# A change to a kernel

A Trainium2 kernel in Tile. Each change is traced through the code before it is run; then its result is given, and at the end why.

## The inputs

From the reference program:

~~~python
D_MODEL = 1024
BATCH = 1
SEQ = 1024
DEPTH = 1
GLA_HEADS = 4
GLA_DK = D_MODEL // 2 // GLA_HEADS
GLA_DV = D_MODEL // GLA_HEADS
GLA_RANK = 16
GLA_GATE_NORM = 16.0
GDN_HEADS = 8
GDN_DK = D_MODEL // GDN_HEADS
GDN_DV = D_MODEL // GDN_HEADS
CONV_K = 4
CHUNK = 64
D_FF = 4 * D_MODEL
EPS = 1e-6
GLA_QK = GLA_HEADS * GLA_DK
GLA_V = GLA_HEADS * GLA_DV
GDN_QK = GDN_HEADS * GDN_DK
GDN_V = GDN_HEADS * GDN_DV
GDN_CONV_DIM = 2 * GDN_QK + GDN_V
IN_WIDTHS = (GLA_QK, GLA_QK, GLA_V, GLA_V, GLA_RANK,
             GDN_CONV_DIM, GDN_V, GDN_HEADS, GDN_HEADS,
             D_MODEL, D_MODEL)
IN_DIM = 2 * GLA_QK + 2 * GLA_V + GLA_RANK + GDN_CONV_DIM + GDN_V + 2 * GDN_HEADS + 2 * D_MODEL
kernel_name = 'hybrid_gla_gdn_gated_merge_block'
_drawn_inputs = setup_inputs
def setup_inputs(seed: int = 0) -> dict:
    key = jax.random.key(seed)
    ks = jax.random.split(key, 24)
    L, D = DEPTH, D_MODEL
    f32 = jnp.float32
    def nrm(k, shape, scale):
        return jax.random.normal(k, shape, f32) * scale
    def gain(k, n):
        return 1.0 + 0.02 * jax.random.normal(k, (L, n), f32)
    dt = jnp.exp(jax.random.uniform(ks[13], (L, GDN_HEADS), f32, np.log(1e-3), np.log(1e-1)))
    return {
        'x': jax.random.normal(ks[0], (BATCH, SEQ, D), f32),
        'c': jax.random.normal(ks[1], (BATCH, D), f32),
        'ada_w': nrm(ks[2], (L, D, 6 * D), D ** -0.5),
        'ada_b': nrm(ks[3], (L, 6 * D), 0.02),
        'pre_mix_w': gain(ks[4], D),
        'post_mix_w': gain(ks[5], D),
        'pre_mlp_w': gain(ks[6], D),
        'post_mlp_w': gain(ks[7], D),
        'w_in': nrm(ks[8], (L, D, IN_DIM), D ** -0.5),
        'gla_w_lr': nrm(ks[9], (L, GLA_RANK, GLA_QK), GLA_RANK ** -0.5),
        'gla_b_lr': nrm(ks[10], (L, GLA_QK), 0.1),
        'gla_onorm_w': gain(ks[11], GLA_DV),
        'gdn_conv_w': nrm(ks[12], (L, CONV_K, GDN_CONV_DIM), CONV_K ** -0.5),
        'gdn_a_log': jnp.log(jax.random.uniform(ks[14], (L, GDN_HEADS), f32, 1.0, 16.0)),
        'gdn_dt_bias': dt + jnp.log(-jnp.expm1(-dt)),
        'gdn_onorm_w': gain(ks[15], GDN_DV),
        'w_branch_gla': nrm(ks[16], (L, GLA_V, D), GLA_V ** -0.5),
        'w_branch_gdn': nrm(ks[17], (L, GDN_V, D), GDN_V ** -0.5),
        'w_out': nrm(ks[18], (L, D, D), D ** -0.5),
        'mlp_w1': nrm(ks[19], (L, D, D_FF), D ** -0.5),
        'mlp_w2': nrm(ks[20], (L, D_FF, D), D_FF ** -0.5),
    }
def setup_inputs(seed=0):
    import zlib
    import numpy as np
    out = dict(_drawn_inputs(seed))
    spreads = {}
    factors = {'pre_mix_w': 3.241,
     'post_mix_w': 4.996,
     'pre_mlp_w': 19.06,
     'post_mlp_w': 24.034,
     'gla_onorm_w': 31.208,
     'gdn_onorm_w': 32.409,
     'gla_b_lr': 3.012}
    for name, (base, spread) in spreads.items():
        noise = np.random.default_rng([zlib.crc32(name.encode()), seed]).standard_normal(out[name].shape)
        drawn = base * np.exp(spread * noise) if base else spread * noise
        out[name] = __import__('jax').numpy.asarray(drawn.astype(out[name].dtype))
    for name, factor in factors.items():
        out[name] = (out[name] * factor).astype(out[name].dtype)
    return out
~~~

## The kernel

This version passes the check below. Parts that the changes do not touch are left out, as marked.

~~~python
from contextlib import ExitStack, nullcontext
import concourse.bass as bass
import concourse.tile as tile
from concourse import mybir
from concourse.masks import make_identity
from concourse._compat import with_exitstack
F32 = mybir.dt.float32
F32R = mybir.dt.float32r
I32 = mybir.dt.int32
U32 = mybir.dt.uint32
AF = mybir.ActivationFunctionType
ALU = mybir.AluOpType
# ... lines 13 to 21 left out
class InOrder:
    def __init__(self, tc, engine):
        self.tc, self.engine, self.strict, self.last, self.recent = tc, engine, False, None, None
    def __getattr__(self, name):
        fn = getattr(self.engine, name)
# ... lines 27 to 37 left out
def block_kernel(ctx: ExitStack, tc: tile.TileContext, x, c, ada_w, ada_b, pre_mix_w, post_mix_w,
                 pre_mlp_w, post_mlp_w, w_in, gla_w_lr, gla_b_lr, gla_onorm_w, gdn_conv_w, gdn_a_log,
                 gdn_dt_bias, gdn_onorm_w, w_branch_gla, w_branch_gdn, w_out, mlp_w1, mlp_w2, out, dbg=None):
# ... lines 41 to 43 left out
    w_out, mlp_w1, mlp_w2, out = w_out[0], mlp_w1[0], mlp_w2[0], out[0]
    cp = ctx.enter_context(tc.tile_pool(name="cp", bufs=1))
    sm = ctx.enter_context(tc.tile_pool(name="sm", bufs=3))
    w4 = ctx.enter_context(tc.tile_pool(name="w4", bufs=1))
# ... lines 48 to 51 left out
    V, A, G, T = engines = [InOrder(tc, e) for e in (nc.vector, nc.scalar, nc.gpsimd, nc.tensor)]
# ... lines 53 to 58 left out
    def t4(shape=(128, 1024), dt=F32, p="t", tag="w4"):
        return w4.tile(list(shape), dt, tag=tag, name=nm(p), bufs=tag_bufs[tag])
    def pmt():
        return pm.tile([128, 1024], F32, tag="pm", name=nm("pm"))
    def pat(shape=(128, 512)):
        return pa.tile(list(shape), F32, tag="pa", name=nm("pa"))
# ... lines 65 to 91 left out
        A.activation(t, ps, AF.Tanh, scale=0.5)
# ... lines 93 to 96 left out
        A.activation(dst, src, AF.Tanh, scale=0.5)
# ... lines 98 to 118 left out
    ident = cp.tile([128, 128], F32, name="ident")
# ... lines 120 to 154 left out
        for kp in range(4):
# ... lines 156 to 173 left out
        A.activation(xT[i], xs[i], AF.Square, accum_out=ssq[:, i:i + 1])
# ... lines 175 to 227 left out
        for _ in range(n):
            T.transpose(ap, ident, ident)
    cols, ps, ps2 = pat(), pmt(), pmt()
# ... lines 231 to 265 left out
    ps, ps2 = pmt(), pmt()
# ... lines 267 to 292 left out
    def at(dt, fn):
        agenda.append((clock[0] + dt, len(agenda) + uid[0] * 100000, fn))
        agenda.sort(key=lambda e: e[:2])
        uid[0] += 1
    def run_due():
        while agenda and agenda[0][0] <= clock[0]:
            fn = agenda.pop(0)[2]
# ... lines 300 to 377 left out
        ps = pmt()
# ... lines 379 to 383 left out
        for _ in range(n):
# ... lines 385 to 441 left out
        for hf in range(2):
# ... lines 443 to 523 left out
                V.tensor_copy(dst, z["ps"][:, i * 64:(i + 1) * 64])
            dump("beta", beta)
            dump("gc", gc)
        for t, fn in ((3, g3), (4, g4), (5, g5), (6, g6), (8, g8), (9, g9), (10, g10), (12, g12), (13, g13),
                      (24, lambda: G.dma_start(decB, dec_d.partition_broadcast(128)))):
# ... lines 529 to 539 left out
        for t, fn in ((32, lr_high), (40, lr_low), (48, wlr_split)):
# ... lines 541 to 549 left out
        A.activation(y, ps, AF.Copy, scale=ccol[:, 3 * 24 + 8 + h:3 * 24 + 8 + h + 1])
# ... lines 551 to 570 left out
    def token_sums(sq, dst, dt, add=0.0):
# ... lines 572 to 592 left out
        G.affine_select(out=r3(Dk[h]), in_=r3(Dk[h]), compare_op=ALU.is_ge, fill=-1e30, base=0,
                        pattern=[[0, 8], [1, 128]], channel_multiplier=-1)
    def key_head(h, k, on, tr, sq, ex, gram, times_):
# ... lines 596 to 600 left out
        def squares(hf):
            if not hf:
                z["tok"] = t4(p="ktok")
            pt = z.pop(hf)
# ... lines 605 to 632 left out
        for hf in range(2):
# ... lines 634 to 653 left out
        ps = pat()
# ... lines 655 to 731 left out
    def gdn_head(h, then=None):
        begin = clock[0]
        def on(t, fn):
            at(begin + t - clock[0], fn)
# ... lines 736 to 766 left out
        def conv_silu(ps, ct, t, late=0):
# ... lines 768 to 788 left out
        def att(hf):
            if not hf:
                z["att"] = t4(p="attT")
            pt = pat()
            for i in range(4):
                sl = slice((hf * 4 + i) * 128, (hf * 4 + i + 1) * 128)
# ... lines 795 to 832 left out
        def c0(t):
            sl = slice(t * 128, (t + 1) * 128)
# ... lines 835 to 847 left out
        def c2(t):
            sl = slice(t * 128, (t + 1) * 128)
# ... lines 850 to 879 left out
        def scale():
            V.tensor_tensor(r3(c["ob"]), r3(c["ob"]), colb(c["rf"], 8), ALU.mult)
        def fin(hf):
            pt, h_ = pat(), slice(hf * 512, (hf + 1) * 512)
# ... lines 884 to 936 left out
    def gla_head(hh):
# ... lines 938 to 953 left out
        def scores(hf):
            pt = pat()
# ... lines 956 to 975 left out
        def ktr(hf):
            pt = pat()
# ... lines 978 to 1009 left out
        def state(t):
            st, sl = c["st"], slice(t * 128, (t + 1) * 128)
# ... lines 1012 to 1021 left out
        def step(t):
            sl = slice(t * 128, (t + 1) * 128)
# ... lines 1024 to 1052 left out
        def fin(ft, g, half):
            if not half:
                c["pt"] = t4((128, 512), p="obT")
            pt = c["pt"]
# ... lines 1057 to 1064 left out
        def fin_pe(ft, g):
            pt, s_ = pat(), sg[ft][:, g * 512:(g + 1) * 512]
# ... lines 1067 to 1079 left out
    def branch_gate():
        for j, ps in enumerate(dense_n(8, h_rhs)):
            s_ = t4(p="sig")
            A.activation(s_, ps, AF.Tanh, scale=0.5)
# ... lines 1084 to 1086 left out
    ADA = ((2048, 16, 72, None), (3072, 24, None, sh2), (4096, 32, None, am2), (5120, 40, 80, None))
    adat = {}
    def ada_rest(n):
        i, k = divmod(n, 8)
        raw = t4(p="araw", tag="sl")
# ... lines 1092 to 1103 left out
    def ada_total(i):
        _, b0, w0, dst = ADA[i]
# ... lines 1106 to 1112 left out
        def total():
            z["ps"] = pat()
            T.matmul(z["ps"][:, 0:32], quad.rearrange("p a b -> p (a b)"), r, start=True, stop=True)
        def columns():
            o = small(8, "gcol", 1) if dst is None else dst
            for c in range(4):
                q = slice(32 * c, 32 * c + 32)
                V.tensor_tensor(o[q], z["ps"][q, 0:32].rearrange("p (t c) -> p c t", c=4)[:, c], bias[q], ALU.add)
            if dst is None:
                V.tensor_tensor(o, o, vcol[:, w0:w0 + 8], ALU.mult)
                at(10, lambda: ada_row(i, o))
            elif dst is am2:
# ... lines 1125 to 1129 left out
    def ada_row(i, g):
        ps, row = pat(), sm.tile([128, 256], F32, tag="gst", name=nm("grow"), bufs=3)[:, 0:128]
        T.transpose(ps[0:8, 0:128], g, ident)
# ... lines 1133 to 1138 left out
        G.affine_select(out=causal, in_=causal, compare_op=ALU.is_ge, fill=0.0, base=0,
                        pattern=[[1, 128]], channel_multiplier=-1)
# ... lines 1141 to 1146 left out
    def on(t, fn):
        at(begin + t - clock[0], fn)
# ... lines 1149 to 1155 left out
    for h, ps in enumerate(dense_n(6, h_rhs), 2):
# ... lines 1157 to 1175 left out
    for j, _ in enumerate(branch_gate()):
# ... lines 1177 to 1193 left out
    sub, add, mul = ALU.subtract, ALU.add, ALU.mult
    HALF = (slice(0, 512), slice(512, 1024))
    FULL = slice(0, 1024)
    def tt(E, o, a, b, op):
        return E.tensor_tensor(o, a, b, op)
    def pair_tile(p, tag="w4", dt=F32):
        return t4((128, 2, 512), dt, p, tag)
# ... lines 1201 to 1203 left out
    def st(t, fn):
        at(stage0[0] + t - clock[0], fn)
    z_ = [[None] * 4 for _ in range(2)]
    class Branch:
# ... lines 1208 to 1210 left out
        def load_x(self, key, tag="w4"):
            ka, tb = key
            self.x[key] = []
            for kp in range(2):
                t = pair_tile("xq", tag)
                DMA.dma_start(t, self.o_d[2 * ka + kp][:, :, HALF[tb]].rearrange("f p q -> p f q"))
# ... lines 1217 to 1221 left out
        def load_w(self, key, ring=False):
            if ring:
                r_ = rp.tile([128, 4, 512], F32, tag="raw", name=nm("raw"))
                ka, cb = key
                DMA.dma_start(r_, self.w[ka * 512:(ka + 1) * 512, HALF[cb]].rearrange("(k p) c -> p k c", p=128))
                self.q[key] = [r_[:, :, h * 256:(h + 1) * 256] for h in range(2)]
            else:
                self.q[key] = [t4((128, 4, 256), p="wq") for _ in range(2)]
                for h in range(2):
                    DMA.dma_start(self.q[key][h], self.src(key, h))
        def add_w(self, key, other):
            for h in range(2):
                G.dma_start(self.q[key][h], self.src(other, h), accum_op=ALU.add)
# ... lines 1235 to 1238 left out
        def x_cast(self, p, key, kp):
            o = self.xo[p, kp] = [pair_tile("oH", dt=F32R), pair_tile("oL", dt=F32R)]
            A.copy(o[0], self.x[key][kp])
        def x_low(self, p, key, kp):
            H, L = self.xo[p, kp]
            tt(V, L, self.x[key][kp], H.bitcast(F32), sub)
        def w_cast(self, p, key, h):
            o = self.wo[p, h] = [t4((128, 4, 256), F32R, "wB", "wt") for _ in range(2)]
            A.copy(o[0], self.q[key][h])
        def w_low(self, p, key, h):
            H, L = self.wo[p, h]
            tt(V, L, self.q[key][h], H.bitcast(F32), sub)
        def x_t2(self, kp):
            t = self.x.setdefault("t2", [None, None])
            t[kp] = pair_tile("xq")
            tt(V, t[kp], self.x[Q22][kp], self.x[Q12][kp], sub)
        def w_neg(self, p, key, h):
            H, L = self.wo[p, h]
            A.activation(L, H.bitcast(F32), AF.Copy, scale=-1.0)
            G.dma_start(L, self.src(key, h), accum_op=ALU.add)
        def load_s(self, cb, tb, h):
            s_ = self.s[cb, tb, h] = pair_tile("sl", "sl")
            DMA.dma_start(s_, sig_d[self.i][2 * cb + h][:, :, HALF[tb]].rearrange("f p q -> p f q"))
        def product(self, p, ps, start):
            for j in range(4):
                for k in range(4):
# ... lines 1265 to 1267 left out
                    o = ps[j // 2][:, HALF[j % 2]]
# ... lines 1269 to 1273 left out
    def r2(ps):
        return ps.rearrange("p (a b) -> p a b", a=2)
# ... lines 1276 to 1282 left out
    def rows_of(r, gated=True):
        for kp in range(2):
            r += [(25 + kp, "x_sum", Q21, Q21, "t2", kp),
                  (26 + kp, "x_cast", "P4", Q21, kp), (27 + kp, "x_low", "P4", Q21, kp),
                  (33 + kp, "x_cast", "P5", Q12, kp), (34 + kp, "x_low", "P5", Q12, kp),
                  (41 + kp, "x_cast", "P3", Q22, kp), (42 + kp, "x_low", "P3", Q22, kp)]
        for h in range(2):
            r += [(32 + 2 * h, "w_cast", "P5", A21, h), (36 + 2 * h, "w_low", "P5", A21, h),
                  (38 + 4 * h, "w_cast", "P3", A12, h), (44 + 3 * h, "w_low", "P3", A12, h)]
# ... lines 1292 to 1294 left out
        return sorted(r, key=lambda e: e[0])
    def split_raw(r, p, key, c0, c1, dma=True, lag=2):
        for h, c_ in ((0, c0), (1, c1)):
            r += [(c_, "w_cast", p, key, h), (c_ + (1 if dma else lag), "w_neg" if dma else "w_low", p, key, h)]
    def gla_plan():
# ... lines 1300 to 1302 left out
        split_raw(r, "P2", A12, -10, -7)
        split_raw(r, "P1", A11, -3, 1)
        split_raw(r, "P4", A22, 22, 25, False, 4)
        for kp in range(2):
            r += [(-6 + kp, "x_cast", "P2", Q21, kp), (-5 + kp, "x_low", "P2", Q21, kp),
                  (-1 + kp, "x_cast", "P1", Q11, kp), (kp, "x_low", "P1", Q11, kp),
                  (1 + kp, "x_sum", Q12, Q12, Q11, kp), (3 + kp, "x_t2", kp), (5 + kp, "x_sum", Q11, "t2", Q11, kp),
                  (8 + kp, "x_cast", "P6", "t2", kp), (9 + kp, "x_low", "P6", "t2", kp),
                  (8 + 2 * kp, "w_sum", A11, A21, A11, kp), (10 + kp, "w_cast", "P6", A11, kp), (12 + kp, "w_low", "P6", A11, kp),
                  (14 + kp, "w_sum", A12, A12, A11, kp), (15 + kp, "w_sum", A11, A22, A11, kp),
                  (17 + kp, "x_cast", "P7", Q11, kp), (18 + kp, "x_low", "P7", Q11, kp),
                  (19 + kp, "w_cast", "P7", A11, kp), (20 + kp, "w_low", "P7", A11, kp)]
        return rows_of(r)
    def next_plan(gated):
        r = [(-28, "load_w", A11, True), (-26, "load_x", Q12), (-24, "load_x", Q11), (-20, "load_w", A12), (-17, "load_x", Q21),
             (-18, "load_w", A21), (-12, "load_x", Q22), (-10, "add_w", A21, A22), (-7, "load_w", A22, True)]
        split_raw(r, "P2", A12, -11, -7)
        split_raw(r, "P1", A11, -3, 1)
        split_raw(r, "P4", A22, 21, 25, False)
        for kp in range(2):
            r += [(-18 + kp, "x_sum", Q12, Q12, Q11, kp),
                  (-7 + kp, "x_cast", "P2", Q21, kp), (-6 + kp, "x_low", "P2", Q21, kp),
                  (-4 + 2 * kp, "x_t2", kp),
                  (1 + kp, "x_cast", "P1", Q11, kp), (2 + kp, "x_low", "P1", Q11, kp),
                  (4 + kp, "w_sum", A11, A21, A11, kp), (6 + kp, "x_sum", Q11, "t2", Q11, kp),
                  (9 + kp, "x_cast", "P6", "t2", kp), (10 + kp, "x_low", "P6", "t2", kp),
                  (18 + kp, "x_cast", "P7", Q11, kp), (19 + kp, "x_low", "P7", Q11, kp),
                  (9 + kp, "w_cast", "P6", A11, kp), (12 + 2 * kp, "w_low", "P6", A11, kp),
                  (15 + kp, "w_sum", A12, A12, A11, kp), (18 + kp, "w_sum", A11, A22, A11, kp),
                  (19 + kp, "w_cast", "P7", A11, kp), (21 + 2 * kp, "w_low", "P7", A11, kp)]
# ... lines 1333 to 1335 left out
    def gla_read(p, ps, h):
        pv, u = r2(ps[h]), ga.u
        if p in ("P2", "P6", "P7"):
            y = u[p, h] = pair_tile("U", "hd" if p == "P2" else "w4")
            A.copy(y, pv)
            return
        cb, tb = {"P1": (0, 0), "P4": (1, 0), "P5": (1, 1), "P3": (0, 1)}[p]
        s_ = ga.s.pop((cb, tb, h))
        if p == "P4":
            y = pair_tile("z")
            V.scalar_tensor_tensor(y, s_, 1.0, pv, add, mul)
        else:
            y = u[{"P1": "P2", "P5": "P7", "P3": "P6"}[p], h]
            tt(V, y, pv, y, add)
            V.scalar_tensor_tensor(y, s_, 1.0, y, add, mul)
        z_[tb][2 * cb + h] = y
    def md_read(p, ps, h):
        pv, u = r2(ps[h]), md.u
        if p in ("P2", "P6", "P7"):
            y = u[p, h] = pair_tile("U", {"P2": "hd", "P6": "sl", "P7": "w4"}[p])
            A.copy(y, pv)
            return
        cb, tb = {"P1": (0, 0), "P4": (1, 0), "P5": (1, 1), "P3": (0, 1)}[p]
        if p == "P4":
            y = pair_tile("U", "hd")
            A.activation(y, pv, AF.Tanh, scale=0.5)
        else:
            y = u.pop(({"P1": "P2", "P5": "P7", "P3": "P6"}[p], h))
            tt(V, y, pv, y, add)
            at(1, lambda: A.activation(y, y, AF.Tanh, scale=0.5))
        at(3, lambda: DMA.dma_start(sig_d[1][2 * cb + h][:, :, HALF[tb]].rearrange("f p q -> p f q"), y))
    def z_add(tb, kp, y):
        tt(V, zf(tb, kp), zf(tb, kp), y, add)
    def gdn_read(p, ps, h):
        pv, u = r2(ps[h]), gd.u
        if p in ("P2", "P6", "P7"):
            y = u[p, h] = pair_tile("U", "hd" if p == "P2" else "w4")
            A.copy(y, pv)
        elif p == "P1":
            y = u["P2", h]
            tt(V, y, pv, y, add)
            V.scalar_tensor_tensor(y, gd.s.pop((0, 0, h)), 1.0, y, add, mul)
            at(9 - 2 * h, lambda: z_add(0, h, y))
        elif p == "P4":
            s_ = gd.s.pop((1, 0, h))
            V.scalar_tensor_tensor(s_, s_, 1.0, pv, add, mul)
            z_add(0, 2 + h, s_)
        else:
            cb = int(p == "P5")
            y = u["P7" if cb else "P6", h]
            tt(V, y, pv, y, add)
            V.scalar_tensor_tensor(y, gd.s.pop((cb, 1, h)), 1.0, y, add, mul)
            z_add(1, 2 * cb + h, y)
            for i in range(2):
                dump("mT", zf(1, 2 * cb + h)[:, i], lambda t, i=i: t[(4 * cb + 2 * h + i) * 128:(4 * cb + 2 * h + i + 1) * 128, HALF[1]])
    def branch(b, read):
        ps = None
        for p in ORDER:
            start = p in ("P2", "P1", "P5")
            if start:
                ps = [pmt(), pmt()]
# ... lines 1397 to 1399 left out
    wx, ww, bq = {}, {}, {}
    B11, B12, B21, B22 = (0, 0), (0, 1), (1, 0), (1, 1)
    def wo_ring(kp):
        raw = rp.tile([128, 2, 1024], F32, tag="raw", name=nm("raw"))
        DMA.dma_start(raw, w_out[kp * 256:(kp + 1) * 256, :].rearrange("(k p) c -> p k c", p=128))
        bq[B11, kp], bq[B12, kp] = raw[:, :, HALF[0]], raw[:, :, HALF[1]]
    def wo_quad(key, kp, tag):
        t = bq[key, kp] = pair_tile("wq", tag)
        DMA.dma_start(t, w_out[512 + kp * 256:768 + kp * 256, HALF[key[1]]].rearrange("(k p) c -> p k c", p=128))
    def b_sum(o, a, b, kp):
        if (o, kp) not in bq:
            bq[o, kp] = pair_tile("wq")
        tt(V, bq[o, kp], bq[a, kp], bq[b, kp], sub)
    sumx = [None, None]
    def aq(key, kp):
        return sumx[kp] if key == "s1" else z_[key[0]][2 * key[1] + kp]
    def a_sum(o, a, b, kp, op=sub):
        if o == "s1":
            sumx[kp] = pair_tile("xq")
        tt(V, aq(o, kp), aq(a, kp), aq(b, kp), op)
    def a_cast(p, key, kp):
        wx[p, kp] = [pair_tile("mH", dt=F32R), pair_tile("mL", dt=F32R)]
        A.copy(wx[p, kp][0], aq(key, kp))
    def a_low(p, key, kp):
        tt(V, wx[p, kp][1], aq(key, kp), wx[p, kp][0].bitcast(F32), sub)
# ... lines 1425 to 1430 stand in the diff
    def out_plan():
# ... lines 1432 to 1447 stand in the diff
                  (25 + kp, b_cast, "P3", B22, kp), (26 + kp, b_low, "P3", B22, kp),
# ... lines 1449 to 1455 stand in the diff
        for j in range(4):
            c_ = slice(j * 128, j * 128 + 128)
            for k in range(4):
                (xH, xL), (wH, wL) = wx[p, k // 2], ww[p, k // 2]
                mmc(ps[j], xH[:, k % 2, c_], wH[:, k % 2], start and k == 0, False, not start)
                mmc(ps[j], xH[:, k % 2, c_], wL[:, k % 2], False, False, not start)
                mmc(ps[j], xL[:, k % 2, c_], wH[:, k % 2], False, k == 3, not start)
                if k % 2:
                    tick()
# ... lines 1465 to 1476 left out
    ORDER = ("P2", "P1", "P6", "P7", "P4", "P5", "P3")
# ... lines 1478 to 1480 left out
    gw1 = t4(p="gw1", tag="hd")
    st(G0 + 52, lambda: DMA.dma_start(gw1, gw_d[0].partition_broadcast(128)))
# ... lines 1483 to 1486 left out
    F = [[None] * 4 for _ in range(2)]
    ops = {}
    def split_op(key, src, kps=(0, 1), tag="w4"):
        for kp in kps:
            H, L = ops[key, kp] = [pair_tile("o" + key, tag, F32R) for _ in range(2)]
            A.copy(H, src[kp])
            tt(V, L, src[kp], H.bitcast(F32), sub)
    va, vb = [small(8, "va") for _ in range(2)], [small(4, "vb") for _ in range(2)]
    Y, xrs, xhs = {}, {}, {}
    def load_x(t):
        xrs[t] = t4(p="xr", tag="sl" if t % 4 < 2 else "w4")
        LD.dma_start(xrs[t], x[t * 128:(t + 1) * 128, :])
    def square(hf, c, j, src):
        if c == 0 and hf == 0:
            out_ = Y["jk"][:, j % 2]
        else:
            if 4 * hf + j not in xhs:
                xhs[4 * hf + j] = t4(p="xh")
            out_ = xhs[4 * hf + j][:, HALF[c]]
# ... lines 1506 to 1512 stand in the diff
        tt(V, v, va[hf][:, a:a + n], va[hf][:, 4 + a:4 + a + n], add)
        V.tensor_scalar(v, v, 1.0 / D, 4 * EPS, ALU.mult, ALU.add)
        rn[hf, a] = rsqrt(v, n)
    def residual(hf, j, a):
        xr, r_ = xrs[4 * hf + j], rn[hf, a][:, j - a:j - a + 1]
        for c in range(2):
            V.scalar_tensor_tensor(xr[:, HALF[c]], Y[hf, c, j // 2][:, j % 2], r_, xr[:, HALF[c]], mul, add)
        dump("x1", xr, lambda y: y[(4 * hf + j) * 128:(4 * hf + j + 1) * 128, :])
        at(2, lambda: LD.dma_start(out[(4 * hf + j) * 128:(4 * hf + j + 1) * 128, :], xr))
    def square2(hf, j):
        A.activation(xhs[4 * hf + j], xrs[4 * hf + j], AF.Square, accum_out=vb[hf][:, j:j + 1])
    def norm2(hf, a, n):
        v = small(n, "cw")
        V.tensor_scalar(v, vb[hf][:, a:a + n], 1.0 / D, EPS, ALU.mult, ALU.add)
        r_ = rsqrt(v, n)
# ... lines 1528 to 1543 stand in the diff
    y_d = [dr.tile([7, 128, 2, 512], F32, name=f"y_d{c}") for c in range(NC_)]
    u_d = [dr.tile([128, 512], F32, name=f"u_d{g}") for g in range(NG)]
    def prod1(ps, w, key, first):
        for k in range(4):
            H, L = ops[key, k // 2]
            wh, wl, xh, xl = w[:, 0, k], w[:, 1, k], H[:, k % 2], L[:, k % 2]
            mmc(ps, wh, xh, first and k == 0, False, not first)
            mmc(ps, wh, xl, False, False, not first)
            mmc(ps, wl, xh, False, k == 3, not first)
            if k % 2:
                tick()
    def w_high(src):
        w = t4((128, 2, 4, 128), F32R, "w1", "wt")
        A.copy(w[:, 0], src)
# ... lines 1558 to 1563 left out
            ring.append(rp.tile([128, 2, 8, 128], F32, tag="raw", name=nm("raw")))
        raw1[g] = ring[g % 4 // 2][:, g % 2]
        LD.dma_start(raw1[g], mlp_w1[:, g * 256:g * 256 + 128].rearrange("(k p) c -> p k c", p=128))
    w1 = {}
    def prep_pass1(g, k, dt):
        src = raw1[g][:, 4 * k:4 * k + 4, :]
        def high():
            w1[g, k] = w_high(src)
        at(dt, high)
        at(dt + 1, lambda: w_low(w1[g, k], src))
# ... lines 1574 to 1599 stand in the diff
        on(t, lambda a=a: square2(0, a))
# ... lines 1601 to 1643 stand in the diff
            ops[key, kp] = [pair_tile("o" + key, tag, F32R) for _ in range(2)]
            A.copy(ops[key, kp][0], src[kp])
        def low(key, src, kp):
            H, L = ops[key, kp]
            tt(V, L, src[kp], H.bitcast(F32), sub)
        def steps(key, o, a, b, tag="w4"):
            if a:
                yield lambda: tt(V, o[0], a[0], b[0], sub)
                yield lambda: (tt(V, o[1], a[1], b[1], sub), cast(key, o, 0, tag))
            else:
                yield lambda: cast(key, o, 0, tag)
            yield lambda: (low(key, o, 0), cast(key, o, 1, tag))
            yield lambda: low(key, o, 1)
        for s_ in (("B22", b22, None, None, "hd"), ("T1", b12, b12, b11), ("T2", b12, b22, b12), ("T3", b11, b12, b11),
                   ("T4", b21, b21, b12)):
            yield from steps(*s_)
    todo = []
    def some(n):
        for _ in range(min(n, len(todo))):
            todo.pop(0)()
# ... lines 1664 to 1671 left out
    def prep_pass2(g):
# ... lines 1673 to 1678 left out
        return [lambda: tt(V, q[1, 0], q[1, 0], q[1, 1], add),
                lambda: (tt(V, q[0, 0], q[1, 0], q[0, 0], sub), high("P5", q[1, 0])),
                lambda: (high("P6", q[0, 0]), low("P5", q[1, 0])),
                lambda: (low("P6", q[0, 0]), tt(V, q[1, 0], q[1, 1], q[0, 0], sub)),
                lambda: (high("P7", q[1, 0]), tt(V, q[0, 1], q[0, 1], q[0, 0], sub), high("P4", q[1, 1])),
                lambda: (low("P7", q[1, 0]), high("P3", q[0, 1])),
                lambda: low("P4", q[1, 1]),
                lambda: low("P3", q[0, 1])]
    uys = {}
    def load_uy(g):
# ... lines 1689 to 1695 stand in the diff
        at(2, lambda: LD.dma_start(dst, src))
    for n, (g, k) in enumerate(PASS1):
        if n + 2 < len(PASS1):
            prep_pass1(*PASS1[n + 2], 0)
        if n % 2 and n // 2 + 4 < NG:
            at(0, lambda n=n: load_pass1(n // 2 + 4))
        if n == 22:
            load_pass2(0, [t4((128, 4, 256), p="raw", tag="sl") for _ in range(2)])
        elif n in (27, 30):
# ... lines 1705 to 1709 left out
        if n == 30:
            p1 = prep_pass2(1)
            for j in range(4):
                at(j, p1.pop(0))
        if n < 30:
            at(0, lambda: some(1))
            if n % 2:
                at(1, lambda: some(1))
        if n == len(PASS1) - 1:
            load_uy(0)
        if k == 0:
            acc1[g] = pat()
            uy1[g] = pair_tile("uy", "sl" if 4 <= g < 10 and g % 3 else "w4")
            prod1(acc1[g], w1.pop((g, 0)), "B11", True)
            A.copy(uy1[g][:, 0], acc1[g])
            store(u_d[g], uy1[g][:, 0])
        else:
            prod1(acc1[g], w1.pop((g, 1)), "B21", False)
            A.activation(uy1[g][:, 1], acc1.pop(g), AF.Relu)
            A.activation(uy1[g][:, 1], uy1[g][:, 1], AF.Square)
            store(y_d[g // 2][0, :, g % 2, :], uy1.pop(g)[:, 1])
    BANK = {"P6": "b", "P5": "c", "P3": "c", "P7": "d", "P4": "d"}
    OPS1 = {"P6": "T2", "P7": "T3", "P5": "T1", "P4": "T4", "P3": "B22"}
    state = {}
    def banks_of(g):
        s_ = state[g] = {}
        p = [pat() for _ in range(3)] if g % 2 else [pmt()]
        if g % 2:
            s_["b"], s_["c"], s_["d"] = p
        else:
            q_ = pmt()
            s_["b"], s_["c"], s_["d"] = p[0][:, HALF[0]], p[0][:, HALF[1]], q_[:, HALF[0]]
        s_["y2"], s_["yx"] = pair_tile("y2"), pair_tile("yx")
        s_["uy"] = uys.pop(g)
# ... lines 1744 to 1746 left out
    def done(g, key):
        s_ = state[g]
        u2, y11 = s_["uy"][:, 0], s_["uy"][:, 1]
        y21, y22, y12 = s_["y2"][:, 0], s_["y2"][:, 1], s_["yx"][:, 0]
        if key == "P6":
            tt(V, u2, s_["b"], u2, add)
        elif key == "P7":
            tt(V, y22, s_["d"], u2, add)
        elif key == "P5":
            tt(V, y22, s_["c"], y22, add)
            relu2(y22)
        elif key == "P4":
# ... lines 1759 to 1763 left out
    def sums_y(g):
        s_ = state[g]
        c, e = g // 2, g % 2
        y11 = s_["uy"][:, 1]
# ... lines 1768 to 1772 left out
        sa, sb = pair_tile("sa"), pair_tile("sb")
# ... lines 1774 to 1779 left out
    def product1(g, key):
        s_ = state[g]
        prod1(s_[BANK[key]], w2p.pop((g, key)), OPS1[key], key not in ("P3", "P4"))
        at(0, lambda: done(g, key))
    GROUPS = ((0,), (1, 2), (3, 4), (5, 6))
    ORD = ("P1", "P2", "P5", "P3", "P6", "P7", "P4")
    SLOT = {"P1": 0, "P2": 1, "P4": 2, "P5": 3, "P6": 4, "P7": 5, "P3": 6}
    seq = [(gi, key, c) for gi, grp in enumerate(GROUPS) for key in ORD for c in grp]
    yo, wop, wb = {}, {}, {}
    def load_w2(c, top):
        if top:
            r_ = rp.tile([128, 2, 1024], F32, tag="raw", name=nm("raw"))
            LD.dma_start(r_, mlp_w2[c * 512:(c + 1) * 512, :].rearrange("(g a p) d -> a p g d", g=2, a=2)[0])
            wb[c, "11"], wb[c, "12"] = r_[:, :, HALF[0]], r_[:, :, HALF[1]]
        else:
            for j, h_ in enumerate(HALF):
                b_ = wb[c, f"2{j + 1}"] = pair_tile("wb")
                LD.dma_start(b_, mlp_w2[c * 512:(c + 1) * 512, h_].rearrange("(g a p) d -> a p g d", g=2, a=2)[1])
    def load_y(n):
        _, key, c = seq[n]
        H, L = yo[n] = pair_tile("yH", "w4", F32R), pair_tile("yL", "w4", F32R)
        LD.dma_start(L.bitcast(F32), y_d[c][SLOT[key]])
    def high_y(n):
        H, L = yo[n]
        A.copy(H, L.bitcast(F32))
    def low_y(n):
        H, L = yo[n]
        tt(V, L, L.bitcast(F32), H.bitcast(F32), sub)
    WSRC = {"P1": "11", "P2": "21", "P5": "12", "P3": "22", "P6": "12", "P7": "11", "P4": "21"}
    def sum_w(n):
        _, key, c = seq[n]
        o, a, b = {"P5": ("12", "12", "11"), "P6": ("12", "22", "12"), "P7": ("11", "12", "11"),
                   "P4": ("21", "21", "12")}.get(key, (None,) * 3)
        if o:
            tt(V, wb[c, o], wb[c, a], wb[c, b], sub)
    def high_w(n):
        _, key, c = seq[n]
        H, L = wop[n] = pair_tile("w2", "wt", F32R), pair_tile("w2", "wt", F32R)
        A.copy(H, wb[c, WSRC[key]])
    def low_w(n):
        _, key, c = seq[n]
        H, L = wop[n]
        tt(V, L, wb[c, WSRC[key]], H.bitcast(F32), sub)
    def stage(n, offs, fn):
        if n + offs < len(seq):
            fn(n + offs)
# ... lines 1826 to 1842 left out
    some(len(todo))
    banks_of(0)
    ahead2 = p1
    product1(0, "P6")
    for g in range(NG):
# ... lines 1848 to 1859 left out
        product1(g, "P7")
        product1(g, "P5")
        if g + 1 < NG:
            banks_of(g + 1)
            product1(g + 1, "P6")
        product1(g, "P4")
        product1(g, "P3")
        for j, fn in enumerate(sums_y(g)):
            at(3 + j, fn)
    gw2 = [None]
    big = [pmt(), pmt()]
    yacc = [t4(p="ya") for _ in range(NT)]
    pend = {}
    def read(gi, key, i, ps):
        a_, h_ = {"P2": (i, 0), "P5": (4 + i, 1), "P3": (i, 1), "P6": (i, 1), "P7": (4 + i, 1), "P4": (4 + i, 0)}[key]
        dst = yacc[a_][:, HALF[h_]]
        if gi == 0 and key in ("P2", "P5", "P3", "P4"):
            A.copy(dst, ps)
        else:
            tt(V, dst, ps, dst, add)
    def read1(i):
        a_ = big[i // 2][:, HALF[i % 2]].unsqueeze(1).to_broadcast([128, 2, 512])
# ... lines 1882 to 1885 left out
    def last_ops():
        c = NC_ - 1
        def yb(s0):
            H, L = yo["e", s0] = pair_tile("yH", "w4", F32R), pair_tile("yL", "w4", F32R)
            LD.dma_start(L.bitcast(F32), y_d[c][s0])
# ... lines 1891 to 1894 left out
        def wh(key, tag):
            H, L = wop["e", key] = pair_tile("w2", tag, F32R), pair_tile("w2", tag, F32R)
            A.copy(H, wb[c, key])
        def wl(key):
            H, L = wop["e", key]
            tt(V, L, wb[c, key], H.bitcast(F32), sub)
        def gate():
            gw2[0] = t4(p="gw2", tag="sl")
# ... lines 1903 to 1910 left out
    for gi, grp in enumerate(GROUPS[1:]):
        n = seq.index((gi + 1, "P1", grp[0]))
# ... lines 1913 to 1915 left out
    for n, dt, fn in last_ops():
        due.setdefault(len(seq) + n, []).append((dt, fn))
    for n in range(len(seq)):
        gi, key, c = seq[n]
        grp = GROUPS[gi]
        first, end = c == grp[0], c == grp[-1]
        for dt, fn in due.get(n, ()):
            at(dt, fn)
        at(0, lambda n=n: stage(n, LOADY, load_y))
        at(0, lambda n=n: stage(n, 2, high_y))
        at(1, lambda n=n: stage(n, 2, low_y))
        at(1, lambda n=n: stage(n, 2, high_w))
        at(2, lambda n=n: stage(n, 2, low_w))
        at(3, lambda n=n: stage(n, 3, sum_w))
        for i in range(4):
            if key == "P1":
                ps = big[i // 2][:, HALF[i % 2]]
                start, cont = gi == 0 and first, gi > 0
            else:
                if first and key in ("P2", "P5", "P6"):
                    banks[i] = pat()
                ps = banks[i]
                start, cont = first and key in ("P2", "P5", "P6"), key not in ("P2", "P5", "P6")
            part(ps, yo[n], wop[n], i, start, end, cont)
            if end and key != "P1":
                at(1, lambda gi=gi, key=key, i=i, ps=ps: read(gi, key, i, ps))
            if end and key == "P1" and gi == len(GROUPS) - 1:
# ... lines 1943 to 1946 left out
    def finish(t, ps):
# ... lines 1948 to 1953 left out
        for i, c_ in enumerate(parts):
            tt(V, ya[:, c_], ps[i] if end else ps, ya[:, c_], add)
            A.activation(jk[:, c_], ya[:, c_], AF.Square, accum_out=v2[:, i:i + 1])
            tt(V, yg[:, c_], ya[:, c_], gw2[0][:, c_], mul)
# ... lines 1958 to 1964 left out
        if not end:
            A.activation(yg, yg, AF.Copy, scale=r)
            G.dma_start(out[rows, :], yg, accum_op=add)
            return
        for i, c_ in enumerate(HALF):
            V.scalar_tensor_tensor(xr[:, c_], yg[:, c_], r, xr[:, c_], ALU.mult, ALU.add)
            (ST if i else LD).dma_start(out[rows, c_], xr[:, c_])
    ENDS = (HALF[0], slice(512, 768), slice(768, 1024))
    YS = {(0, 0): 0, (0, 1): 1, (1, 0): 3, (1, 1): 2}
    flush()
    for t in range(NT):
        hf, to = t // 4, slice(t % 4 * 128, t % 4 * 128 + 128)
        end = t == NT - 1
        ps = [pat() for _ in ENDS] if end else pmt()
        for i, cs in enumerate(ENDS if end else (None,)):
            for a_ in range(2):
                H, L = yo["e", YS[hf, a_]]
                for f in range(2):
                    for (lh, w_) in ((H, 0), (H, 1), (L, 0)):
                        for cf in ((cs.start // 512,) if end else (0, 1)):
                            w = wop["e", f"{a_ + 1}{cf + 1}"][w_]
                            o_, w = (ps[i], w[:, f, cs.start % 512:(cs.stop - 1) % 512 + 1]) if end else (ps[:, HALF[cf]], w[:, f])
                            T.matmul(o_[:, :cs.stop - cs.start] if end else o_, lh[:, f, to], w,
                                     start=(a_ == 0 and f == 0 and w_ == 0 and lh is H), stop=(a_ == 1 and f == 1 and lh is L))
# ... lines 1989 to 1991 left out
_INS = ['x', 'c', 'ada_w', 'ada_b', 'pre_mix_w', 'post_mix_w', 'pre_mlp_w', 'post_mlp_w', 'w_in', 'gla_w_lr',
        'gla_b_lr', 'gla_onorm_w', 'gdn_conv_w', 'gdn_a_log', 'gdn_dt_bias', 'gdn_onorm_w', 'w_branch_gla',
        'w_branch_gdn', 'w_out', 'mlp_w1', 'mlp_w2']
# ... lines 1995 to 2014 left out
~~~

## The check

Each version is built for the chip and then run in the instruction-level simulator with its race detector on. The run must end, and the outputs must be finite and agree with the reference within bounds. A version can fail by a data race, a semaphore race, a deadlock, NaN or inf, wrong values, a read of memory that it has not written, or a refusal by the build. The simulator fills memory that was never written with NaN and refuses most reads of bytes that still belong to an earlier tile. Tile gives a tile its slot at its first write; tiles of one tag take their slots in the order in which the code first writes them, while other ready work may be reordered; a deadlock over slots is found when the kernel is built. The race detector takes semaphore waits and drains, with what follows from them, as order. Queue order serves between TensorE's matmuls and transposes, except in the row-tile case below; on another engine it does not order a compute instruction's write after an earlier compute instruction's read, whatever the distance. It also counts as data races, when nothing orders them, two engines on one PSUM bank and 32-partition quadrant, reads included; two matmuls from different row tiles of one tiling mode into one bank and quadrant; and two Pool instructions in which different Q7 cores both read or both write the same 16 partitions, the cores being counted from each operand's start partition. A wait on an engine's compute instruction covers its earlier compute instructions. Most reads of SBUF or PSUM bytes last written under another tensor's name are refused, padding included.

## Change 1, to the kernel above

~~~diff
--- before.py
+++ after.py
@@ -1425,6 +1425,11 @@
     def b_cast(p, key, kp):
         ww[p, kp] = [pair_tile("wO", "wt", F32R) for _ in range(2)]
         A.copy(ww[p, kp][0], bq[key, kp])
+    def b_neg(p, key, kp):
+        H, L = ww[p, kp]
+        A.activation(L, H.bitcast(F32), AF.Copy, scale=-1.0)
+        r0 = key[0] * 512 + kp * 256
+        G.dma_start(L, w_out[r0:r0 + 256, HALF[key[1]]].rearrange("(k p) c -> p k c", p=128), accum_op=ALU.add)
     def b_low(p, key, kp):
         tt(V, ww[p, kp][1], bq[key, kp], ww[p, kp][0].bitcast(F32), sub)
     Z11, Z12, Z21, Z22 = (0, 0), (0, 1), (1, 0), (1, 1)
@@ -1432,16 +1437,16 @@
         r = [(-27, wo_ring, 0), (-24, wo_ring, 1)]
         for kp in range(2):
             r += [(-21 + kp, wo_quad, B21, kp, "hd"), (-13 + kp, wo_quad, B22, kp, "w4"),
-                  (-11 + 4 * kp, b_cast, "P2", B21, kp), (-10 + 4 * kp, b_low, "P2", B21, kp),
+                  (-11 + 4 * kp, b_cast, "P2", B21, kp), (-10 + 4 * kp, b_neg, "P2", B21, kp),
                   (-10 + kp, a_cast, "P2", Z12, kp), (-9 + kp, a_low, "P2", Z12, kp),
-                  (-3 + 4 * kp, b_cast, "P1", B11, kp), (-2 + 4 * kp, b_low, "P1", B11, kp),
+                  (-3 + 4 * kp, b_cast, "P1", B11, kp), (-2 + 4 * kp, b_neg, "P1", B11, kp),
                   (-4 + kp, a_cast, "P1", Z11, kp), (-3 + kp, a_low, "P1", Z11, kp),
                   (4 + kp, b_sum, B11, B12, B11, kp), (6 + kp, b_sum, "t2", B22, B11, kp),
                   (1 + 3 * kp, a_sum, "s1", Z21, Z22, kp, add), (2 + 3 * kp, a_sum, Z11, "s1", Z11, kp),
                   (6 + kp, a_cast, "P6", Z11, kp), (8 + kp, a_low, "P6", Z11, kp),
                   (9 + kp, b_cast, "P6", "t2", kp), (10 + kp, b_low, "P6", "t2", kp),
-                  (12 + kp, a_sum, Z12, Z12, Z11, kp), (14 + kp, a_sum, Z21, Z22, Z11, kp),
-                  (14 + kp, a_cast, "P5", "s1", kp), (16 + kp, a_low, "P5", "s1", kp),
+                  (15 + kp, a_sum, Z12, Z12, Z11, kp), (19 + kp, a_sum, Z21, Z22, Z11, kp),
+                  (13 + kp, a_cast, "P5", "s1", kp), (17 + kp, a_low, "P5", "s1", kp),
                   (17 + kp, b_cast, "P5", B11, kp), (18 + kp, b_low, "P5", B11, kp),
                   (20 + kp, b_sum, B12, B22, B12, kp), (22 + kp, b_sum, B21, B21, "t2", kp),
                   (20 + kp, a_cast, "P3", Z12, kp), (21 + kp, a_low, "P3", Z12, kp),
@@ -1449,7 +1454,7 @@
                   (24 + kp, a_cast, "P7", Z21, kp), (25 + kp, a_low, "P7", Z21, kp),
                   (29 + kp, a_cast, "P4", Z22, kp), (30 + kp, a_low, "P4", Z22, kp),
                   (33 + kp, b_cast, "P7", B12, kp), (34 + kp, b_low, "P7", B12, kp),
-                  (41 + kp, b_cast, "P4", B21, kp), (42 + kp, b_low, "P4", B21, kp)]
+                  (41 + kp, b_cast, "P4", B21, kp), (41 + 4 * kp, b_low, "P4", B21, kp)]
         for t, fn, *a in sorted(r, key=lambda e: e[0]):
             st(G0 + 56 + t, lambda fn=fn, a=a: fn(*a))
     def out_product(p, ps, start):
@@ -1506,7 +1511,7 @@
         A.activation(out_, src, AF.Square, accum_out=va[hf][:, 4 * c + j:4 * c + j + 1])
     def weigh(hf, c, h):
         y = Y[hf, c, h]
-        tt(G, y, y, gw1[:, HALF[c]].unsqueeze(1).to_broadcast([128, 2, 512]), mul)
+        tt(V, y, y, gw1[:, HALF[c]].unsqueeze(1).to_broadcast([128, 2, 512]), mul)
     rn = {}
     def norm1(hf, a, n):
         v = small(n, "cv")
@@ -1528,16 +1533,16 @@
         for j in range(a, a + n):
             V.tensor_scalar(xhs[4 * hf + j], xrs.pop(4 * hf + j), r_[:, j - a:j - a + 1], None, ALU.mult)
     def turn(hf, a, g):
-        pt = pmt()
-        for i in range(4):
+        pt = pat()
+        for i in range(2):
             for e in range(2):
                 T.transpose(pt[:, i * 256 + e * 128:i * 256 + e * 128 + 128],
-                            xhs[4 * hf + a + e][:, (4 * g + i) * 128:(4 * g + i + 1) * 128], ident)
-        for i in range(4):
-            k = 4 * g + i
-            if F[hf][k // 2] is None:
-                F[hf][k // 2] = pair_tile("F")
-            A.activation(F[hf][k // 2][:, k % 2, a * 128:(a + 2) * 128], pt[:, i * 256:(i + 1) * 256], AF.Identity,
+                            xhs[4 * hf + a + e][:, (2 * g + i) * 128:(2 * g + i + 1) * 128], ident)
+        if F[hf][g] is None:
+            F[hf][g] = pair_tile("F")
+        for i in range(2):
+            k = 2 * g + i
+            A.activation(F[hf][g][:, i, a * 128:(a + 2) * 128], pt[:, i * 256:(i + 1) * 256], AF.Identity,
                          scale=am2[:, k:k + 1], bias=sh2[:, k:k + 1])
     NG = 16
     NC_ = 8
@@ -1574,26 +1579,29 @@
     base = clock[0]
     def on(t, fn):
         at(base + t - clock[0], fn)
-    def four(ps):
-        return [ps[j // 2][:, HALF[j % 2]] for j in range(4)]
-    def copy_y(key, ps):
+    def copy_y(key, h, ps):
         y = Y[key] = pair_tile("y")
+        for e in range(2):
+            A.copy(y[:, e], ps[2 * h + e])
+    def copy_first(h, ps):
+        y = Y[0, 0, h] = pair_tile("y")
         A.copy(y, r2(ps))
-    def add_y(key, j, ps):
-        y = Y[key][:, j % 2]
+    def first_half(j, ps):
+        y = Y[0, 0, j // 2][:, j % 2]
         tt(V, y, ps, y, add)
-    def first_half(h, ps):
-        tt(V, Y[0, 0, h], r2(ps), Y[0, 0, h], add)
     def second_half(j, ps):
         square(0, 1, j, ps)
         if j % 2 == 0:
             Y[0, 1, j // 2] = pair_tile("y", "hd")
         tt(V, Y[0, 1, j // 2][:, j % 2], ps, gw1[:, HALF[1]], mul)
+    def add_y(c, h, ps):
+        y = Y[1, c, h]
+        tt(V, y, r2(ps), y, add)
     for t, n in ((6, 0), (8, 1), (26, 2), (28, 3), (48, 4), (50, 5), (55, 6), (57, 7)):
         on(t, lambda n=n: load_x(n))
     for h in range(2):
         on(14 + 4 * h, lambda h=h: (Y.__setitem__("jk", pair_tile("jk")), [square(0, 0, 2 * h + e, Y[0, 0, h][:, e]) for e in range(2)]))
-        on(16 + 4 * h, lambda h=h: weigh(0, 0, h))
+        on(26 + 2 * h, lambda h=h: weigh(0, 0, h))
     for a, t in ((0, 38), (2, 42)):
         on(t, lambda a=a: (norm1(0, a, 2), residual(0, a, a), residual(0, a + 1, a)))
     for a, t in ((0, 40), (2, 45)):
@@ -1601,43 +1609,44 @@
         on(t + 1, lambda a=a: square2(0, a + 1))
     for a, t in ((0, 42), (2, 47)):
         on(t, lambda a=a: norm2(0, a, 2))
-    for a, t in ((0, 45), (2, 51)):
-        for g in range(2):
-            on(t + g, lambda a=a, g=g: turn(0, a, g))
+    for a, t in ((0, 49), (2, 53)):
+        for g in range(4):
+            on(t + g // 2, lambda a=a, g=g: turn(0, a, g))
     for kp in range(2):
-        on(53 + kp, lambda kp=kp: split_op("B11", F[0][0:2], (kp,)))
-        on(56 + kp, lambda kp=kp: split_op("B21", F[0][2:4], (kp,)))
+        on(55 + kp, lambda kp=kp: split_op("B11", F[0][0:2], (kp,)))
+        on(58 + kp, lambda kp=kp: split_op("B21", F[0][2:4], (kp,)))
         on(38 + 2 * kp, lambda kp=kp: (load_pass1(2 * kp), load_pass1(2 * kp + 1)))
     on(49, lambda: prep_pass1(0, 0, 0))
     on(51, lambda: prep_pass1(1, 0, 0))
     for n, (c, h) in enumerate(((1, 0), (1, 1), (0, 0), (0, 1))):
         on((56, 57, 59, 60)[n], lambda c=c, h=h: [square(1, c, 2 * h + e, Y[1, c, h][:, e]) for e in range(2)])
         on((57, 58, 60, 61)[n], lambda c=c, h=h: weigh(1, c, h))
-    on(64, lambda: norm1(1, 0, 4))
+    on(66, lambda: norm1(1, 0, 4))
     for j in range(4):
-        on(64 + j, lambda j=j: residual(1, j, 0))
-        on(66 + j, lambda j=j: square2(1, j))
-    on(71, lambda: norm2(1, 0, 4))
-    for n in range(4):
-        on(74 + n, lambda n=n: turn(1, n // 2 * 2, n % 2))
-    psb, psc = None, None
+        on(67 + 2 * j, lambda j=j: residual(1, j, 0))
+        on(69 + 2 * j, lambda j=j: square2(1, j))
+    on(77, lambda: norm2(1, 0, 4))
+    for n in range(8):
+        on(79 + n // 2, lambda n=n: turn(1, n // 4 * 2, n % 4))
+    psa, psb, psc = [pmt(), pmt()], None, None
     for p in ("P2", "P1", "P6", "P5", "P3", "P7", "P4"):
-        if p in ("P2", "P1"):
-            psb = [pmt(), pmt()]
+        if p == "P1":
+            psb = [pat() for _ in range(4)]
         elif p == "P7":
-            psc = [pat() for _ in range(4)]
+            psc = [pmt(), pmt()]
         for h in range(2):
-            if p == "P1":
-                at(5 + 4 * h, lambda h=h, ps=psb: first_half(h, ps[h]))
-            elif p in ("P2", "P6", "P5"):
-                key = {"P2": (0, 0, h), "P6": (1, 0, h), "P5": (1, 1, h)}[p]
-                at(5 + 4 * h, lambda h=h, ps=psb, key=key: copy_y(key, ps[h]))
+            if p == "P2":
+                at(5 + 4 * h, lambda h=h: copy_first(h, psa[h]))
+            elif p in ("P6", "P5"):
+                at(5 + 4 * h, lambda h=h, c=int(p == "P5"): copy_y((1, c, h), h, psb))
+            elif p in ("P7", "P4"):
+                at(5 + 4 * h, lambda h=h, c=int(p == "P7"): add_y(c, h, psc[h]))
         for j in range(4):
-            if p == "P3":
-                at(3 + 2 * j, lambda j=j, ps=psb: second_half(j, four(ps)[j]))
-            elif p in ("P7", "P4"):
-                at(3 + 2 * j, lambda j=j, ps=psc, c=int(p == "P7"): add_y((1, c, j // 2), j, ps[j]))
-        out_product(p, psc if p in ("P7", "P4") else four(psb), p in ("P2", "P1", "P7"))
+            if p in ("P1", "P3"):
+                at(3 + 2 * j, lambda j=j, fn=first_half if p == "P1" else second_half: fn(j, psb[j]))
+        two = psa if p == "P2" else psc
+        out_product(p, psb if p in ("P1", "P6", "P5", "P3") else [two[j // 2][:, HALF[j % 2]] for j in range(4)],
+                    p in ("P2", "P1", "P7"))
     def t_ops():
         b11, b21, b12, b22 = [F[hf][2 * kh:2 * kh + 2] for hf in range(2) for kh in range(2)]
         def cast(key, src, kp, tag="w4"):
@@ -1689,7 +1698,7 @@
         uy = uys[g] = pair_tile("uy")
         LD.dma_start(uy[:, 0], u_d[g])
         LD.dma_start(uy[:, 1], y_d[g // 2][0, :, g % 2, :])
-    at(23, lambda: todo.extend(t_ops()))
+    at(27, lambda: todo.extend(t_ops()))
     PASS1 = [(0, 0)] + [e for g in range(NG - 1) for e in ((g + 1, 0), (g, 1))] + [(NG - 1, 1)]
     acc1, uy1 = {}, {}
     def store(dst, src):
~~~

### Trace

1. Hunks, in the diff's order.
 - `b_neg` is added: L = -H on A, then a Pool accumulate DMA from `w_out` into L (tag `wt`).
 - `out_plan`: the P2 and P1 low parts use `b_neg`; the Z12 and Z21 sums move to 15 and 19, the P5 cast to 13 and low to 17, the P4 low to 41 and 45.
 - `weigh` moves from G to V.
 - `turn` takes a one-bank `pat`, with two F planes per call.
 - Products: P2 in `psa` (two `pmt`), P1/P6/P5/P3 in `psb` (four `pat`), P7/P4 in `psc` (two `pmt`), with new readers.
 - Later times move, and `t_ops` goes from 23 to 27.

2. `b_neg` operands. B21 is (1,0): kp=1 gives r0 = 512+256 = 768, rows 768 to 1023, columns 0 to 511. `wo_quad` loads `w_out[512 + kp * 256:768 + kp * 256, HALF[key[1]]]`, the same block. B11 is (0,0): rows 0-255 and 256-511, columns 0-511, as `wo_ring` holds in `raw[:, :, HALF[0]]`. Both views are [128,2,512], the shape of L. So L = W - H, which is what `b_low` gives. The Trainium skill's DMA page ties accumulate and cast to the Pool queue; the call is `G.dma_start`.

3. Does the accumulate read L before anyone wrote it? `A.activation(L, H.bitcast(F32), AF.Copy, scale=-1.0)` precedes it and covers every element; H was written by `b_cast` one unit earlier (-11 then -10; -3 then -2; kp=1: -7 then -6, 1 then 2). That page warns that an accumulating DMA holds nothing between its read and its write. Here the only earlier access to L is the A write and the only later ones are matmul reads, all through tile L, which Tile orders with semaphores. Each destination element is named once. P1 begins at 8, after 2.

4. Moved sums. "s1" = Z21+Z22 at 1 and 4; Z11 = s1-Z11 at 2 and 5; Z11 is cast at 6 and 7, low at 8 and 9. Z12 -= Z11 now falls at 15 and 16; Z12's P2 cast and low lie at -10 to -8, and its P3 cast at 20 and 21. Z21 = Z22-Z11 falls at 19 and 20, its P7 cast at 24. Z22's own cast is at 29. P5 reads "s1" at 13 to 18 and starts at 24. Every producer still precedes its reader, with the algebra unchanged. P4 low at 41 and 45 precedes P4 at 48, and the next `wt` user printed, `prep_pass1` at 49, comes after both.

5. Do the w4 slots tighten into a deadlock? Z11, in tag `hd`, stays live to 19 and 20 instead of 14 and 15; near 14 `w4` holds z 6, s1 2, P1 4, P6 4, P5 H 2, B22 2, t2 2, Y 2, jk 1, about 25. The bufs of `w4` are in left-out lines. P1's four operands are released by matmuls that end at 16 and need only operands emitted earlier, so a wait at 14 does not close on itself through them. By 20, s1 and P1 are gone and the sum is about 23. No cycle shows in the printed lines.

6. Product clock: eight ticks each, so P2 0-8, P1 8-16, P6 16-24, P5 24-32, P3 32-40, P7 40-48, P4 48-56. `copy_first` at 5 and 9 reads `psa[h]`, holding j = 2h and 2h+1. `first_half` at 11, 13, 15, 17 adds bank j to `Y[0, 0, j // 2][:, j % 2]`. First trip: Y[0,0,0] is written at 5, added to at 11. Last: Y[0,0,1] is written at 9, added to at 17. The squares at 14 and 18 follow, and the weighting at 26 and 28 follows them.

7. Accumulation in `psb`: `start` holds for P2, P1, P7 only, so P6, P5 and P3 add onto P1, as they did on the old second pair. `copy_y` for P6 at 21 reads banks 0 and 1 after j=1 ended at 20 and before P5 touches bank 0 at 24; at 25 it reads banks 2 and 3, which P5 reaches at 28. P5 at 29 and 33 is alike against P3. `second_half` reads at 35, 37, 39, 41. Is a lambda bound late to the wrong list? `psb` and `psc` are each assigned once after None, before their readers are queued, so late binding gives the right tiles. P7 goes to c=1 and P4 to c=0, as before.

8. PSUM banks. P2's `pmt` pair is read by 9; P7's comes at 40. The four `pat` serve 8 to 41; the next printed `pat` users are `turn` at 49 and `acc1` at 56. The passing code already held four `pat` at P7, so four slots exist. A hidden `pat` user between 8 and 41 cannot be seen. A and V touching one bank, as in `second_half`, share a tile, and Tile's bank tracking serializes two engines on it within a tensor. Two live tiles never share a bank.

9. `turn`: pt columns i*256+e*128+128 end at 512. g runs 0 to 3, k = 2g+i up to 7, and F[hf][g] is allocated once. For hf=0, calls at 49, 50, 53, 54 follow `norm2` at 42 and 47 and precede the B11 split at 55 and 56, with B21 at 58 and 59. B11 kp=0 is emitted by 55, before `prod1` at 56; kp=1 at 56 precedes k=2 at 57. B21 is first used at n=2, clock 60. Both are in time.

10. Second half: P4 adds c=0 at 53 and 57, squared at 59 and 60; c=1 ends at 49, squared at 56 and 57. Weighting ends at 61, `norm1` at 66, residuals 67 to 73, squares 69 to 75, `norm2` 77, turns 79 to 82. `t_ops` is read at 56+27 = 83, after the last turn, so F[1] is full. From n=14 to 29 there are 16+8 pops for 3+16 = 19 steps, and `some(len(todo))` drains any rest.

11. `weigh` on V: both operands lie in SBUF, start at partition 0 and are legal there. This removes a Pool access and adds none.

12. Weighing: no printed line gives a misordered value, an unwritten read or a bank overlap. The riskiest new access is the accumulate into L, closed by the A write of the same tile before it. The remaining doubt is slot pressure in `w4` and `pat`, whose bufs are out of sight. The forecast is a pass.

Verdict before the run: it passes the check (chance of passing: 84 in 100).

### Result

The version deadlocked.

~~~text
DeadlockException: Deadlock detected!
Tile uy3153_11378 (needed by I-11400, InstTensorCopy from kernel.py::29) is waiting for a slot of tag 'sl' of pool 'w4' (bufs=2); all of that tag's slots are held by xr3056_11068, xr3066_11101.
If the tiles on a line above must be live at the same time, raise bufs= for their tag or give some of them another tag.
  line 2020, in kernel: with _tile.TileContext(nc) as tc:
~~~

## Trying a fix

The `uy` tile wants one of the two `sl` slots, both held by `xr` tiles. In pass 1 the first `uy` tagged `sl` is g = 4, at n = 7; its product runs from 70 to 72, then `A.copy` writes it. The `sl` rows loaded at 48 and 50 are 4 and 5, whose last reader is `norm2(1, 0, 4)`, now at 77. It needs all four `square2` sums, and those at 73 and 75 follow the waiting copy on the in-order A. Thus the copy waits for `norm2`, `norm2` for squares behind the copy. The change's `norm2` at 77 and its stretched squares set this off; they ended at 71 before. A repair must emit the chain before 72. Moving tags would load `w4`, whose size is hidden.

~~~diff
--- before.py
+++ after.py
@@ -1622,9 +1622,9 @@
         on((56, 57, 59, 60)[n], lambda c=c, h=h: [square(1, c, 2 * h + e, Y[1, c, h][:, e]) for e in range(2)])
         on((57, 58, 60, 61)[n], lambda c=c, h=h: weigh(1, c, h))
-    on(66, lambda: norm1(1, 0, 4))
+    on(64, lambda: norm1(1, 0, 4))
     for j in range(4):
-        on(67 + 2 * j, lambda j=j: residual(1, j, 0))
-        on(69 + 2 * j, lambda j=j: square2(1, j))
-    on(77, lambda: norm2(1, 0, 4))
+        on(64 + j, lambda j=j: residual(1, j, 0))
+        on(66 + j, lambda j=j: square2(1, j))
+    on(71, lambda: norm2(1, 0, 4))
     for n in range(8):
         on(79 + n // 2, lambda n=n: turn(1, n // 4 * 2, n % 4))
~~~

Squares end at 69 and `norm2` stands at 71, so both `sl` rows have their last reads emitted before the copy at 72. The inputs are ready: squares of Y at 60, weighting at 61, `norm1` at 64. The `turn` calls stay at 79 to 82, with `t_ops` at 83. The `xh` tiles therefore wait longer for their transposes, about 21 `w4` tiles near 81, below the earlier peak. Hidden `w4` or `pat` limits later in pass 1 remain the risk. Chance of passing: 85 in 100.

The patched version passed the check.

The run confirms that moving the chain ahead of the copy at 72 cures the deadlock; the patched version was not run on a chip. It gives up the staggered second-half times, and it covers g = 5, written at 76. Two readings need correcting: "they ended at 71 before" is true of `norm2`, the squares having ended at 69; and "must emit the chain before 72" is too narrow, since a later first `sl` write would also break this cycle.

## Why change 1 failed

The rule that decides the case is the check's: a tile gets its slot at its first write, and tiles of one tag are first written in code order. So, where no other slot of the tag can come free, the last reader of a held slot must not depend on work that comes, on one in-order engine, after the write waiting for that slot. That the squares stay behind the copy when the kernel is built rests on `InOrder`, whose body is left out, since ready work may otherwise be reordered. The strict FIFO queue of which the Trainium skill's PSUM page speaks only keeps the order that A is given.

Before the change, the order of emission kept these lines clear: the squares ended at 69 and `norm2` stood at 71, ahead of the copy at 72.

On a chip. The build stops while the instructions are being ordered, so no program exists and nothing reaches a chip.

The trace in hindsight. No step visited tag `sl`. Step 5 asked "Do the w4 slots tighten into a deadlock?" and counted only tag `w4` near clocks 14 and 20, so its "No cycle shows in the printed lines" was wider than that count. Step 10 listed "`norm2` 77" and, of what follows it, checked only the turns and `t_ops`. It did not ask what the longer life of xr 4 and 5 does to later users of their slots.

The printed code had most of it: the tag choice in `load_x`, `"sl" if 4 <= g < 10 and g % 3` in the PASS1 loop, and entry (4,0) at n=7, whose copy falls at 56+14+2 = 72. That `sl` has two slots is known only from the message, as `tag_bufs` is left out. Step 12 placed the slot doubt in `w4` and `pat`; the pool `w4` was the right one, but the tag was `sl`, so its forecast of a pass was wrong.

Restoring the four time lines alone made the patched version pass, with the moved turns and `t_ops` of steps 9 and 10 left in place.

To carry over. When a change delays the last reader of a tile, or brings forward the first write of another tile of its tag, list the other tiles of its tag and compare the clock of their first write with the new time. If that write comes earlier and no slot of the tag is free, check whether anything the last reader needs, directly or through other engines, is queued behind that write on its in-order engine.
